# A change to a kernel

A Trainium2 kernel in Tile for eight cores. Each change is traced through the code before it is run; then its result is given, and at the end why.

## The inputs

From the reference program:

~~~python
D_MODEL = 1024
BATCH = 1
SEQ = 2048
DEPTH = 1
EXPAND = 2
D_INNER = EXPAND * D_MODEL
D_SB = D_INNER // 2
D_SSD = D_INNER - D_SB
SB_HEAD_DIM = 64
SB_HEADS = D_SB // SB_HEAD_DIM
SB_BLOCK = 128
SSD_HEAD_DIM = 64
SSD_HEADS = D_SSD // SSD_HEAD_DIM
SSD_GROUPS = 2
SSD_STATE = 128
SSD_CHUNK = 128
CONV_W = 4
CONV_DIM = D_SSD + 2 * SSD_GROUPS * SSD_STATE
D_IN_PROJ = 4 * D_SB + D_SSD + CONV_DIM + SSD_HEADS
EPS = 1e-6
kernel_name = "hymba_stickbreaking_ssd_layer"
_drawn_inputs = setup_float32
def setup_float32(seed: int = 0) -> dict:
    key = jax.random.key(0)
    ks = jax.random.split(key, 14)
    f32 = jnp.float32
    x = jax.random.normal(ks[0], (BATCH, SEQ, D_MODEL), f32)
    norm_w = 1.0 + 0.02 * jax.random.normal(ks[1], (DEPTH, D_MODEL), f32)
    w_in = jax.random.normal(ks[2], (DEPTH, D_MODEL, D_IN_PROJ), f32) * D_MODEL ** -0.5
    q_norm_w = 1.0 + 0.02 * jax.random.normal(ks[3], (DEPTH, SB_HEAD_DIM), f32)
    k_norm_w = 1.0 + 0.02 * jax.random.normal(ks[4], (DEPTH, SB_HEAD_DIM), f32)
    conv_w = jax.random.normal(ks[5], (DEPTH, CONV_W, CONV_DIM), f32) * CONV_W ** -0.5
    conv_b = 0.01 * jax.random.normal(ks[6], (DEPTH, CONV_DIM), f32)
    u = jax.random.uniform(ks[7], (DEPTH, SSD_HEADS), f32)
    dt0 = jnp.exp(u * (math.log(0.1) - math.log(0.001)) + math.log(0.001))
    dt_bias = dt0 + jnp.log(-jnp.expm1(-dt0))
    A_log = jnp.log(jax.random.uniform(ks[8], (DEPTH, SSD_HEADS), f32, minval=1.0, maxval=16.0))
    D_skip = 1.0 + 0.02 * jax.random.normal(ks[9], (DEPTH, SSD_HEADS), f32)
    sb_norm_w = 1.0 + 0.02 * jax.random.normal(ks[10], (DEPTH, D_SB), f32)
    ssd_norm_w = 1.0 + 0.02 * jax.random.normal(ks[11], (DEPTH, D_SSD), f32)
    w_out = jax.random.normal(ks[12], (DEPTH, D_INNER, D_MODEL), f32) * D_INNER ** -0.5
    return {"x": x, "norm_w": norm_w, "w_in": w_in, "q_norm_w": q_norm_w,
            "k_norm_w": k_norm_w, "conv_w": conv_w, "conv_b": conv_b,
            "dt_bias": dt_bias, "A_log": A_log, "D_skip": D_skip,
            "sb_norm_w": sb_norm_w, "ssd_norm_w": ssd_norm_w, "w_out": w_out}
def setup_float32(seed=0):
    import zlib
    import numpy as np
    out = dict(_drawn_inputs(seed))
    spreads = {}
    factors = {'q_norm_w': 8.0,
     'k_norm_w': 8.0,
     'conv_b': 7.279,
     'D_skip': 7.032,
     'sb_norm_w': 5.843,
     'ssd_norm_w': 5.686}
    for name, (base, spread) in spreads.items():
        noise = np.random.default_rng([zlib.crc32(name.encode()), seed]).standard_normal(out[name].shape)
        drawn = base * np.exp(spread * noise) if base else spread * noise
        out[name] = __import__('jax').numpy.asarray(drawn.astype(out[name].dtype))
    for name, factor in factors.items():
        out[name] = (out[name] * factor).astype(out[name].dtype)
    return out
def setup_inputs():
    return {k: jnp.asarray(v).astype(jnp.bfloat16) for k, v in setup_float32(0).items()}
~~~

## The kernel

This version passes the check below. Parts that the changes do not touch are left out, as marked.

~~~python
from concourse import bass, mybir
F32 = mybir.dt.float32
BF = mybir.dt.bfloat16
AF = mybir.ActivationFunctionType
ALU = mybir.AluOpType
AX = mybir.AxisListType
EPS = 1e-6
NEG = -29952.0
def input_shard_spec():
    return {}
def hi16(ap):
    names = " ".join("abcd"[i] for i in range(len(ap.shape) - 2))
    v = ap.bitcast(BF)
    return v.rearrange(f"p {names} (f two) -> p {names} f two", two=2)[..., 1]
def kernel(tc, ins, outs):
    nc = tc.nc
    x, w_in, w_out, out = ins["x"], ins["w_in"], ins["w_out"], outs[0]
    PS = bass.MemoryType.PSUM
    groups = [list(range(8))]
    pid = nc.sync.partition_id()
    pid_act = nc.scalar.partition_id()
    from contextlib import ExitStack
    es = ExitStack()
    with es, nc.allow_non_contiguous_dma(reason="small parameter loads"):
        cst = es.enter_context(tc.tile_pool(name="cst", bufs=1))
        per = es.enter_context(tc.tile_pool(name="per", bufs=1))
        ps = es.enter_context(tc.tile_pool(name="ps", bufs=1, space=PS))
        spp = es.enter_context(tc.tile_pool(name="spp", bufs=1))
        lat = spp
        def k2(name, shape, dt=F32):
            return spp.tile(shape, dt, name=name, tag="k2", bufs=8)
        def mmt(name, dt=F32, tag="mm", bufs=2):
            return ps.tile([128, 512 if dt == F32 else 1024], dt, name=name, tag=tag, bufs=bufs)
        st = per.tile([128, 2, 2, 1024], BF, name="st", tag="st", bufs=1)
        xo = st[:, 0]
        nc.sync.dma_start(out=xo[:, 0, :], in_=x[0, bass.ds(pid * 128, 128), :])
        nc.scalar.dma_start(out=xo[:, 1, :], in_=x[0, bass.ds(pid_act * 128 + 1024, 128), :])
        xr = per.tile([128, 2, 1024], BF, name="xr")
        ident = cst.tile([128, 128], BF, name="ident")
        nc.gpsimd.memset(ident[:], 0.0)
        nc.gpsimd.affine_select(out=ident[:], in_=ident[:], compare_op=ALU.not_equal, fill=1.0, base=0, pattern=[[-1, 128]], channel_multiplier=1)
        mhalf = cst.tile([128, 8], F32, name="mhalf")
        nc.vector.memset(mhalf[:], -0.5)
        nw = cst.tile([128, 8], BF, name="nw")
        nc.sync.dma_start(out=nw[:], in_=ins["norm_w"][0, :].rearrange("(k p) -> p k", p=128))
        W1 = per.tile([128, 8, 386], BF, name="W1", tag="W1", bufs=1)
        W2 = per.tile([128, 8, 256], BF, name="W2", tag="W2", bufs=1)
        W3 = per.tile([128, 8, 384], BF, name="W3", tag="W3", bufs=1)
        grp = pid // 4
        def wload(dst, off):
            n = dst.shape[2]
            return nc.sync.dma_start(out=dst, in_=w_in[0, :, bass.ds(off, n)].rearrange("(k p) c -> p k c", p=128))
        for s in range(3):
            wload(W1[:, :, s * 128:(s + 1) * 128], pid * 128 + s * 1024)
        wload(W1[:, :, 384:386], pid * 2 + 6656)
        qkw = cst.tile([128, 2], BF, name="qkw")
        hp = cst.tile([128, 3, 2], BF, name="hp")
        cw = cst.tile([128, 3, 5], BF, name="cw")
        onw = cst.tile([128, 16], BF, name="onw")
        def rsq(dst, src, scale, n):
            nc.gpsimd.tensor_scalar(out=dst, in0=src, scalar1=scale, scalar2=EPS, op0=ALU.mult, op1=ALU.add)
            nc.gpsimd.tensor_tensor(out=dst, in0=dst, in1=mhalf[:, 0:n], op=ALU.pow)
        def late_loads(behind):
            ld = []
            for h in range(2):
                ld.append(nc.sync.dma_start(out=qkw[h * 64:h * 64 + 64, 0:1], in_=ins["q_norm_w"][0, :].rearrange("(p o) -> p o", o=1)))
                ld.append(nc.sync.dma_start(out=qkw[h * 64:h * 64 + 64, 1:2], in_=ins["k_norm_w"][0, :].rearrange("(p o) -> p o", o=1)))
            for i, nm in enumerate(("dt_bias", "A_log", "D_skip")):
                ld.append(nc.sync.dma_start(out=hp[:, i, :], in_=ins[nm][0:1, bass.ds(pid * 2, 2)].to_broadcast([128, 2])))
            ld.append(wload(W3[:, :, 0:128], pid * 128 + 5120))
            ld.append(wload(W3[:, :, 128:256], grp * 128 + 6144))
            ld.append(wload(W3[:, :, 256:384], grp * 128 + 6400))
            for i, off in enumerate((pid * 128, grp * 128 + 1024, grp * 128 + 1280)):
                ld.append(nc.sync.dma_start(out=cw[:, i, 0:4], in_=ins["conv_w"][0, :, bass.ds(off, 128)].rearrange("w p -> p w")))
                ld.append(nc.sync.dma_start(out=cw[:, i, 4:5], in_=ins["conv_b"][0, bass.ds(off, 128)].rearrange("(p o) -> p o", o=1)))
            for s in range(2):
                ld.append(wload(W2[:, :, s * 128:(s + 1) * 128], pid * 128 + (3 + s) * 1024))
            for Q in range(4):
                ld.append(nc.sync.dma_start(out=xr[64 * (Q % 2):64 * (Q % 2) + 64, Q // 2, :], in_=x[0, bass.ds(pid * 64 + Q * 512, 64), :]))
            ld.append(nc.sync.dma_start(out=onw[:, 0:8], in_=ins["sb_norm_w"][0, :].rearrange("(k p) -> p k", p=128)))
            ld.append(nc.sync.dma_start(out=onw[:, 8:16], in_=ins["ssd_norm_w"][0, :].rearrange("(k p) -> p k", p=128)))
            for i in ld:
                tc.add_manual_dep(i.ins, behind.ins.name, mybir.DependencyInfo(mybir.DependencyClass.Sync, mybir.DependencyReason.DATA), reason="behind the all-gather")
        hT = [per.tile([128, 8, 8, 128], BF, name=f"hT{p}", tag="big", bufs=2) for p in range(2)]
        hown = [st[:, 1, p, :].rearrange("p (k t) -> p k t", k=8) for p in range(2)]
        for p in range(2):
            ssx = cst.tile([128, 1], F32, name=f"ssx{p}")
            hn = k2("hn", [128, 1024], BF)
            nc.scalar.activation(hn[:], xo[:, p, :], AF.Square, accum_out=ssx[:])
            rx = cst.tile([128, 1], F32, name=f"rx{p}")
            rsq(rx[:], ssx[:], 1.0 / 1024, 1)
            nc.vector.tensor_scalar(out=hn[:], in0=xo[:, p, :], scalar1=rx[:], scalar2=None, op0=ALU.mult)
            tpp = mmt("tpx", BF)
            for k in range(8):
                nc.tensor.transpose(tpp[:, k * 128:(k + 1) * 128], hn[:, k * 128:(k + 1) * 128], ident[:])
# ... lines 96 to 101 left out
        def h_tile(T, k):
            return hT[T // 8][:, T % 8, k, :]
        late_loads(hw)
        ones = cst.tile([128, 128], BF, name="ones")
        nc.vector.memset(ones[:], 1.0)
        nones = cst.tile([128, 128], BF, name="nones")
        nc.vector.memset(nones[:], -1.0)
        ntri = cst.tile([128, 128], BF, name="ntri")
        nc.gpsimd.affine_select(out=ntri[:], in_=nones[:], compare_op=ALU.is_gt, fill=0.0, base=0, pattern=[[-1, 128]], channel_multiplier=1)
        zero = cst.tile([128, 128], BF, name="zero")
        nc.vector.memset(zero[:], 0.0)
        sbmask = cst.tile([128, 128], BF, name="sbmask")
        nc.gpsimd.affine_select(out=sbmask[:], in_=zero[:], compare_op=ALU.is_gt, fill=NEG, base=0, pattern=[[1, 128]], channel_multiplier=-1)
        sdmask = cst.tile([128, 128], BF, name="sdmask")
        nc.gpsimd.affine_select(out=sdmask[:], in_=zero[:], compare_op=ALU.is_ge, fill=NEG, base=0, pattern=[[1, 128]], channel_multiplier=-1)
        onesf = cst.tile([128, 128], F32, name="onesf")
        nc.vector.memset(onesf[:], 1.0)
        triuf = cst.tile([128, 128], F32, name="triuf")
        nc.gpsimd.affine_select(out=triuf[:], in_=onesf[:], compare_op=ALU.is_ge, fill=0.0, base=0, pattern=[[1, 128]], channel_multiplier=-1)
        triu = cst.tile([128, 128], BF, name="triu")
        nc.vector.tensor_copy(triu[:], triuf[:])
        qz = [per.tile([128, 2048], BF, name=f"qz{h}") for h in range(2)]
        for h in range(2):
            nc.vector.memset(qz[h][64 - 64 * h:128 - 64 * h, :], 0.0)
        kT = per.tile([128, 2048], BF, name="kT")
        v = per.tile([128, 16, 128], BF, name="v")
        dtr = per.tile([128, 16, 2], F32, name="dtr")
        wqk = cst.tile([128, 1], F32, name="wqk")
        nc.vector.tensor_scalar(out=wqk[:], in0=qkw[:, 0:1], scalar1=qkw[:, 1:2], scalar2=0.125, op0=ALU.mult, op1=ALU.mult)
        def proj_qkv(T):
# ... lines 132 to 141 left out
            ss = cst.tile([128, 4], F32, name="ssq", tag="ssq", bufs=4)
            nc.vector.tensor_reduce(ss[:], sq, axis=AX.X, op=ALU.add)
            rq = cst.tile([128, 4], F32, name="rq", tag="rq", bufs=4)
            rsq(rq[:], ss[:], 1.0 / 64, 4)
            qn = spp.tile([128, 4, 64], BF, name="qn", tag="qn", bufs=3)
            nc.vector.tensor_tensor(out=qn[:], in0=raw, in1=rq[:].unsqueeze(2).to_broadcast([128, 4, 64]), op=ALU.mult)
            return qn
        def turn_qk(T, qn):
            tq = mmt("tq", BF, tag="tp", bufs=1)
            qf = qn[:].rearrange("p a b -> p (a b)")
            nc.tensor.transpose(tq[:, 0:128], qf[:, 0:128], ident[:])
            nc.tensor.transpose(tq[:, 128:256], qf[:, 128:256], ident[:])
            sl = slice(T * 128, T * 128 + 128)
            for h in range(2):
                hs = slice(64 * h, 64 * h + 64)
                nc.vector.tensor_scalar(out=qz[h][hs, sl], in0=tq[hs, 0:128], scalar1=wqk[hs, :], scalar2=None, op0=ALU.mult)
            nc.scalar.copy(kT[:, sl], tq[:, 128:256])
        xbc = [per.tile([128, 2048], BF, name=f"xbc{i}") for i in range(3)]
        cwf = cst.tile([128, 3, 5], F32, name="cwf")
# ... lines 161 to 163 left out
        U = {}
        def proj_xbc(i, q4):
            if q4 == 0:
                dgs[i] = spp.tile([128, 4, 128], BF, name="dg", tag="dg", bufs=2)
# ... lines 168 to 172 left out
            u = spp.tile([128, 516], BF, name="U", tag="U", bufs=3)
# ... lines 174 to 178 left out
            U[i, q4] = u
        def conv(i, q4):
            cv = mmt("cv")
            for t in range(4):
                nc.tensor.matmul(cv[:], lhsT=dgs[i][:, t, :], rhs=U[i, q4][:, t:t + 512], start=(t == 0), stop=(t == 3))
            nc.scalar.activation(xbc[i][:, 512 * q4:512 * q4 + 512], cv[:], AF.Identity, bias=cwf[:, i, 4:5], scale=0.5)
        zh = per.tile([128, 16, 256], BF, name="zh", tag="st", bufs=1)
        def proj_z(T):
            acc = mmt("pz")
            for k in range(8):
                nc.tensor.matmul(acc[:, 0:256], lhsT=h_tile(T, k), rhs=W2[:, k, :], start=(k == 0), stop=(k == 7))
            nc.vector.tensor_scalar(out=zh[:, T, :], in0=acc[:, 0:256], scalar1=0.5, scalar2=None, op0=ALU.mult)
        Et = {}
        def alloc_e(Q):
            if Q == 3:
                e3 = per.tile([128, 6, 2048], BF, name="e3", tag="e3", bufs=1)
            for J in range(Q + 1):
                for h in range(2):
                    if J == Q:
                        Et[Q, J, h] = per.tile([128, 1280], BF, name=f"E{Q}{J}{h}", tag="Ed", bufs=4)[:]
                    elif Q == 3:
                        Et[Q, J, h] = e3[:, 2 * J + h, :]
                    else:
                        Et[Q, J, h] = per.tile([128, 2048], BF, name=f"E{Q}{J}{h}", tag="Eo", bufs=4)[:]
        DOFF = [0, 512, 896, 1152]
        def evw(Q, J, h, b):
            if J == Q:
                return Et[Q, J, h][:, DOFF[b]:DOFF[b] + 512 - 128 * b], 128 * b
            return Et[Q, J, h][:, 512 * b:512 * b + 512], 0
        G = {}
        Yd = {}
        class Step:
            def __init__(self, u, Q, j1, h):
                self.u, self.Q, self.j1, self.h = u, Q, j1, h
                self.diag = j1 >= 4 * Q
                self.offs = [max(0, 128 * (j - 4 * Q)) for j in (j1, j1 - 1)]
            def first(self):
                S = spp.tile([128, 1024], F32, name="S", tag="S", bufs=4)
# ... lines 217 to 239 left out
                elif self.j1 > 1:
                    Y = k2("Y", [128, 512])
                    nc.gpsimd.tensor_tensor(out=Y[:], in0=self.S[0], in1=self.S[1], op=ALU.add)
                    self.out = Y[:]
            def grow(self, Y, S):
                n = S.shape[1]
                Y2 = k2("Y", [128, 512])
                nc.gpsimd.tensor_copy(Y2[:, 0:128], S[:, 0:128])
                nc.gpsimd.tensor_tensor(out=Y2[:, 128:n], in0=Y, in1=S[:, 128:n], op=ALU.add)
                return Y2[:, 0:n]
            def second(self):
                for a in range(2):
                    z, S, Y = self.z[a], self.S[a], self.Y[a]
                    n = S.shape[1]
                    nc.tensor.matmul(z[:, 0:n], lhsT=ntri[:], rhs=hi16(S), start=False, stop=True, skip_group_check=True)
                    if Y is not None:
                        nc.tensor.matmul(z[:, n - Y.shape[1]:n], lhsT=nones[:], rhs=hi16(Y), start=False, stop=True, skip_group_check=True)
                    j = self.j1 - a
                    nc.vector.tensor_tensor(out=evw(self.Q, j // 4, self.h, j % 4)[0], in0=z[:, 0:n], in1=S, op=ALU.subtract)
        def carry(Q, J, Ys):
            cs = mmt("cs", tag="cs", bufs=1)
            for h in range(2):
                for i in range(4):
                    nc.tensor.matmul(cs[:, h * 4 + i:h * 4 + i + 1], lhsT=hi16(Ys[h][:, i * 128:(i + 1) * 128]), rhs=ones[:, 0:1], start=True, stop=True)
            if J == 2 * Q:
                G[Q] = cst.tile([128, 6, 8], F32, name=f"R{Q}")
                nc.vector.tensor_copy(G[Q][:, J - 1, :], cs[:, 0:8])
            else:
                nc.vector.tensor_tensor(out=G[Q][:, J - 1, :], in0=cs[:, 0:8], in1=G[Q][:, J, :], op=ALU.add)
        def gates(Q):
            z4 = zh[:, 4 * Q:4 * Q + 4, :]
            th = k2("th", [128, 4, 256], BF)
            nc.scalar.activation(th[:], z4, AF.Tanh)
            nc.vector.scalar_tensor_tensor(out=z4, in0=th[:], scalar=1.0, in1=z4, op0=ALU.add, op1=ALU.mult)
        def silu_xbc(i, hf):
            xb = xbc[i][:, 1024 * hf:1024 * hf + 1024]
            th = k2("th", [128, 1024], BF)
            nc.scalar.activation(th[:], xb, AF.Tanh)
            nc.vector.scalar_tensor_tensor(out=xb, in0=th[:], scalar=1.0, in1=xb, op0=ALU.add, op1=ALU.mult)
        grecv = [[lat.tile([128, 8, 2, 64], BF, name=f"gr{i}{p}") for p in range(2)] for i in range(2)]
        def exchange(i, Q, gsend):
            dst = grecv[i][Q // 2][:, :, Q % 2, :]
            with tc.collective(replica_groups=groups, shared_outs=[dst], sems=1) as cc:
                (rs,) = cc.sems
                inc = cc.remote_dma_broadcast_einops(dst, gsend[:], remote_sem=rs, rearrange="R p S f -> S p R f")
                cc.wait_inc(rs, inc, acquire=[dst])
        def send4(i, g, Q):
            tp = mmt("tg", BF, tag="tp", bufs=1)
            for a in range(4):
                nc.tensor.transpose(tp[:, a * 128:(a + 1) * 128], g[:, a, :], ident[:])
            gsend = lat.tile([128, 8, 64], BF, name="gs", tag="gs", bufs=2)
            nc.vector.tensor_copy(gsend[:].rearrange("p a b -> p (a b)"), tp[:, 0:512])
            exchange(i, Q, gsend)
        oacc, Gq = {}, {}
        def exp_g(Q):
            if Q > 0:
                Gq[Q] = cst.tile([128, 6, 2, 4], F32, name=f"G{Q}")
                nc.scalar.activation(Gq[Q][:, 0:2 * Q].rearrange("p a b c -> p (a b c)"), G[Q][:, 0:2 * Q, :].rearrange("p a b -> p (a b)"), AF.Exp, scale=-1.0)
        def exp_e(Q, J, h):
            E = Et[Q, J, h]
            nc.scalar.activation(E, E, AF.Exp)
        def pv(Q, J, half):
            o = mmt("o")
            ov = o[:].rearrange("p (i h d) -> p i h d", i=4, h=2)
            for i in range(4):
                for h in range(2):
                    bs = [b for b in half if J < Q or b <= i]
                    for n, b in enumerate(bs):
                        e, off = evw(Q, J, h, b)
                        nc.tensor.matmul(ov[:, i, h, :], lhsT=e[:, i * 128 - off:i * 128 - off + 128], rhs=v[:, 4 * J + b, 64 * h:64 * h + 64],
                                         start=(n == 0), stop=(n == len(bs) - 1))
            if J == Q:
                oacc[Q] = lat.tile([128, 4, 2, 64], F32, name="oacc", tag="oacc", bufs=2)
                nc.vector.tensor_copy(oacc[Q][:], ov)
            else:
                acc = oacc[Q]
                tmp = k2("otmp", [128, 4, 2, 64])
                gb = Gq[Q][:, 2 * J + half[0] // 2, :, :].rearrange("p h i -> p i h").unsqueeze(3).to_broadcast([128, 4, 2, 64])
                nc.vector.tensor_tensor(out=tmp[:], in0=ov, in1=gb, op=ALU.mult)
                nc.gpsimd.tensor_tensor(out=acc[:], in0=acc[:], in1=tmp[:], op=ALU.add)
        def pv_list(Q):
            r = [(0.9, lambda: pv(Q, Q, (0, 1, 2, 3)))]
            for J in range(Q - 1, -1, -1):
                for half in ((2, 3), (0, 1)):
                    r.append((0.6, lambda J=J, half=half: pv(Q, J, half)))
            return r
        def attn_end(Q):
            g = lat.tile([128, 4, 128], BF, name="gsb", tag="gb", bufs=1)
            nc.vector.tensor_tensor(out=g[:], in0=oacc[Q][:].rearrange("p i h d -> p i (h d)"), in1=zh[:, 4 * Q:4 * Q + 4, 0:128], op=ALU.mult)
            return lambda: send4(0, g, Q)
        dts = per.tile([128, 32], F32, name="dts")
        ab = cst.tile([128, 2], F32, name="ab")
        dtb = dts[:].rearrange("p (a b) -> p a b", b=2)
        dA = lat.tile([128, 16, 2], F32, name="dA")
        dAh = lat.tile([128, 32], BF, name="dAh")
        dAl = lat.tile([128, 32], BF, name="dAl")
        acs = lat.tile([128, 32], F32, name="acs")
        ea = lat.tile([128, 16, 2], F32, name="ea")
        de = lat.tile([128, 16, 2], F32, name="de")
        dec = lat.tile([128, 16, 2], F32, name="dec")
        diagD = cst.tile([128, 128], BF, name="diagD")
        state = lat.tile([128, 128], F32, name="state")
        fl = lambda t: t[:].rearrange("p a b -> p (a b)")
        def ssd_setup():
            nc.scalar.activation(ab[:], hp[:, 1, :], AF.Exp)
            nab = cst.tile([128, 2], F32, name="nab")
            nc.vector.tensor_scalar(out=nab[:], in0=ab[:], scalar1=-1.0, scalar2=None, op0=ALU.mult)
            nc.vector.tensor_tensor(out=dA[:], in0=dtb, in1=nab[:].unsqueeze(1).to_broadcast([128, 16, 2]), op=ALU.mult)
            nc.vector.tensor_copy(dAh[:], fl(dA))
            nc.vector.tensor_tensor(out=dAl[:], in0=fl(dA), in1=dAh[:], op=ALU.subtract)
            a1 = mmt("a1", tag="cs", bufs=1)
            nc.tensor.matmul(a1[:, 0:32], lhsT=triuf[:], rhs=fl(dA), start=True, stop=True)
            a2 = mmt("a2")
            nc.tensor.matmul(a2[:, 0:32], lhsT=onesf[:], rhs=fl(dA), start=True, stop=True)
            nc.vector.tensor_copy(acs[:], a1[:, 0:32])
            dd = lat.tile([128, 32], F32, name="dd")
            nc.vector.tensor_tensor(out=dd[:], in0=a2[:, 0:32], in1=acs[:], op=ALU.subtract)
            nc.scalar.activation(fl(de), dd[:], AF.Exp)
            nc.scalar.activation(fl(ea), acs[:], AF.Exp)
            nc.scalar.activation(fl(dec), a2[:, 0:32], AF.Exp)
            for h in range(2):
                hsl = slice(64 * h, 64 * h + 64)
                nc.vector.tensor_scalar(out=diagD[:, hsl], in0=ident[:, hsl], scalar1=hp[:, 2, h:h + 1], scalar2=None, op0=ALU.mult)
            nc.vector.memset(state[:], 0.0)
        Lt, wts, xds = {}, {}, {}
        La = [per.tile([128, 4, 2, 2, 128], BF, name=f"L{i}", tag=f"W{1 + 2 * i}", bufs=1) for i in range(0)]
        def ssd_seg(p2):
            c2 = 2 * p2
            if p2 % 4 == 0:
                La.append(per.tile([128, 4, 2, 2, 128], BF, name=f"L{p2 // 4}", tag=("W1", "W3")[p2 // 4], bufs=1))
            ar = mmt("ar")
            for a in range(4):
                ch = c2 * 2 + a
                sl = ar[:, a * 128:(a + 1) * 128]
                nc.tensor.matmul(sl, lhsT=dAh[:, ch:ch + 1].to_broadcast([128, 128]), rhs=triu[:], start=True, stop=False)
                nc.tensor.matmul(sl, lhsT=dAl[:, ch:ch + 1].to_broadcast([128, 128]), rhs=triu[:], start=False, stop=False)
                nc.tensor.matmul(sl, lhsT=ident[:], rhs=sdmask[:], start=False, stop=True)
            seg = k2("seg", [128, 4, 128])
            nc.vector.tensor_tensor(out=seg[:], in0=ar[:].rearrange("p (a t) -> p a t", a=4), in1=acs[:, c2 * 2:c2 * 2 + 4].unsqueeze(2).to_broadcast([128, 4, 128]), op=ALU.subtract)
            Lt[p2] = La[p2 // 4][:, p2 % 4], seg
        def ssd_exp(p2):
            L, seg = Lt[p2]
            nc.scalar.activation(L.rearrange("p c h t -> p (c h t)"), seg[:].rearrange("p a t -> p (a t)"), AF.Exp)
        def ssd_a(p2):
            cb = mmt("cb")
            for a in range(2):
                cs = slice((2 * p2 + a) * 128, (2 * p2 + a) * 128 + 128)
                nc.tensor.matmul(cb[:, a * 128:a * 128 + 128], lhsT=xbc[1][:, cs], rhs=xbc[2][:, cs], start=True, stop=True)
            wt = lat.tile([128, 2, 2, 128], BF, name="wt", tag="wt", bufs=2)
            cbs = lat.tile([128, 2, 128], BF, name="cbs", tag="cbs", bufs=2)
            nc.scalar.copy(cbs[:].rearrange("p c t -> p (c t)"), cb[:, 0:256])
            nc.vector.tensor_tensor(out=wt[:], in0=cbs[:].unsqueeze(2).to_broadcast([128, 2, 2, 128]), in1=Lt[p2][0], op=ALU.mult)
            tp = mmt("tx", BF, tag="tp", bufs=1)
            for a in range(2):
                cs = slice((2 * p2 + a) * 128, (2 * p2 + a) * 128 + 128)
                nc.tensor.transpose(tp[:, a * 128:a * 128 + 128], xbc[0][:, cs], ident[:])
                nc.tensor.transpose(tp[:, 256 + a * 128:384 + a * 128], xbc[1][:, cs], ident[:])
            dt2 = dtb[:, 2 * p2:2 * p2 + 2, :].rearrange("p a b -> p (a b)").unsqueeze(2).to_broadcast([128, 4, 64])
            de2 = de[:, 2 * p2:2 * p2 + 2, :].rearrange("p a b -> p (a b)").unsqueeze(2).to_broadcast([128, 4, 64])
            xdt = lat.tile([128, 4, 64], BF, name="xdt", tag="xdt", bufs=2)
            nc.vector.tensor_tensor(out=xdt[:], in0=tp[:, 0:256].rearrange("p (h d) -> p h d", d=64), in1=dt2, op=ALU.mult)
            bt = lat.tile([128, 256], BF, name="bt", tag="bt", bufs=2)
            nc.scalar.copy(bt[:], tp[:, 256:512])
            xde = lat.tile([128, 4, 64], BF, name="xde", tag="xde", bufs=2)
            nc.gpsimd.tensor_tensor(out=xde[:], in0=xdt[:], in1=de2, op=ALU.mult)
            wts[p2] = wt, xdt, bt, xde
        gss = {}
        def ssd_b(p2):
            wt, xdt, bt, xde = wts[p2]
            yy = mmt("yy")
            yd, yo = yy[:, 0:256], yy[:, 256:512]
            for a in range(2):
                c = 2 * p2 + a
                cs = slice(c * 128, c * 128 + 128)
                y = yd[:, a * 128:a * 128 + 128]
                nc.tensor.matmul(y, lhsT=xbc[0][:, cs], rhs=diagD[:], start=True, stop=True)
                for h in range(2):
                    nc.tensor.matmul(y[:, 64 * h:64 * h + 64], lhsT=wt[:, a, h, :], rhs=xdt[:, 2 * a + h, :], start=False, stop=True, skip_group_check=True)
            st = mmt("st", tag="cs", bufs=1)
            for a in range(2):
                if 2 * p2 + a < 15:
                    nc.tensor.matmul(st[:, a * 128:a * 128 + 128], lhsT=bt[:, a * 128:a * 128 + 128], rhs=xde[:, 2 * a:2 * a + 2, :].rearrange("p h d -> p (h d)"), start=True, stop=True)
            for a in range(2):
                c = 2 * p2 + a
                stb = lat.tile([128, 128], BF, name="stb", tag="stb", bufs=4)
                nc.scalar.copy(stb[:], state[:])
                cs = slice(c * 128, c * 128 + 128)
                nc.tensor.matmul(yo[:, a * 128:a * 128 + 128], lhsT=xbc[2][:, cs], rhs=stb[:], start=True, stop=True)
                if c < 15:
                    for h in range(2):
                        hsl = slice(64 * h, 64 * h + 64)
                        nc.vector.scalar_tensor_tensor(out=state[:, hsl], in0=state[:, hsl], scalar=dec[:, c, h:h + 1], in1=st[:, a * 128 + 64 * h:a * 128 + 64 * h + 64], op0=ALU.mult, op1=ALU.add)
            c2 = 2 * p2
            y1 = k2("y1", [128, 4, 64])
            y1f = y1[:].rearrange("p a d -> p (a d)")
            nc.vector.tensor_tensor(out=y1[:], in0=yo.rearrange("p (a d) -> p a d", d=64), in1=ea[:, c2:c2 + 2, :].rearrange("p a b -> p (a b)").unsqueeze(2).to_broadcast([128, 4, 64]), op=ALU.mult)
            nc.vector.tensor_tensor(out=y1f, in0=yd, in1=y1f, op=ALU.add)
            Q, half = divmod(p2, 2)
            if half == 0:
                gss[Q] = lat.tile([128, 4, 128], BF, name="gssd", tag="g", bufs=2)
            g = gss[Q][:, 2 * half:2 * half + 2, :]
            nc.gpsimd.tensor_tensor(out=g, in0=y1f.rearrange("p (a b) -> p a b", a=2), in1=zh[:, c2:c2 + 2, 128:256], op=ALU.mult)
        wo = [None, None]
        onwf = cst.tile([128, 16], F32, name="onwf")
        nc.vector.tensor_copy(onwf[:], onw[:])
        def load_wo():
            for i in range(2):
                wo[i] = per.tile([128, 8, 1024], BF, name=f"wo{i}", tag="big", bufs=2)
            for m in (*range(8, 16), *range(8)):
                w = wo[m // 8][:, m % 8, :]
                nc.sync.dma_start(out=w, in_=w_out[0, m * 128:(m + 1) * 128, :])
        def scale_wo(m):
            w = wo[m // 8][:, m % 8, :]
            nc.scalar.activation(w, w, AF.Copy, scale=onwf[:, m:m + 1])
        def rnorm(i, p):
            sq = k2("sqg", [128, 8, 2, 64], BF)
            nc.vector.tensor_tensor(out=sq[:], in0=grecv[i][p][:], in1=grecv[i][p][:], op=ALU.mult)
            sp = mmt("ssg", tag="cs", bufs=1)
            for s in range(8):
                nc.tensor.matmul(sp[:, 0:1], lhsT=sq[:, s, :, :], rhs=ones[:, 0:1], start=(s == 0), stop=(s == 7))
            ss = cst.tile([128, 1], F32, name=f"ss{i}{p}")
            nc.vector.tensor_copy(ss[:], sp[:, 0:1])
            r = cst.tile([128, 1], F32, name=f"r{i}{p}")
            rsq(r[:], ss[:], 1.0 / 1024, 1)
            return r
        def rnorm_q(Q):
# ... lines 466 to 472 left out
            r = cst.tile([128, 1], F32, name=f"rq{Q}")
# ... lines 474 to 477 left out
        def share(ob, Q0, nq, ns):
            q0 = Q0 % 2
            ofull = per.tile([128, 8, 1024], BF, name="ofull", tag="e3", bufs=1) if Q0 not in shared else shared[Q0]
            shared[Q0] = ofull
            P = slice(64 * q0, 64 * q0 + 64 * nq)
            dst = ofull[P, :, ns]
            with tc.collective(replica_groups=groups, shared_outs=[dst], sems=1) as cc:
                (rs,) = cc.sems
                inc = cc.remote_dma_broadcast_einops(dst, ob[P, ns], remote_sem=rs, repeat="R p f -> S p R f")
                cc.wait_inc(rs, inc, acquire=[dst])
            for q in range(nq):
                Q = Q0 + q
                hs = slice(64 * (q0 + q), 64 * (q0 + q) + 64)
                nc.sync.dma_start(out=out[0, Q * 512:Q * 512 + 512, ns].rearrange("(s t) d -> t s d", t=64), in_=ofull[hs, :, ns])
        shared = {}
        NS = [slice(0, 512), slice(512, 1024)]
        def half_ssd(p):
            r = rnorm(1, p)
            t = per.tile([128, 1024], F32, name=f"ot{p}", tag=f"W{3 - p}", bufs=1)
            for ns in NS:
                op = mmt("op", tag="mm", bufs=2)
                for s in range(8):
                    nc.tensor.matmul(op[:], lhsT=grecv[1][p][:, s, :, :], rhs=wo[1][:, s, ns], start=(s == 0), stop=(s == 7))
                nc.vector.scalar_tensor_tensor(out=t[:, ns], in0=op[:], scalar=r[:], in1=xr[:, p, ns], op0=ALU.mult, op1=ALU.add)
            return t
        def half_sb(p, t):
            r = rnorm(0, p)
            ob = obs[:, p, :]
            for ns in NS:
                op = mmt("op", tag="mm", bufs=2)
                for s in range(8):
                    nc.tensor.matmul(op[:], lhsT=grecv[0][p][:, s, :, :], rhs=wo[0][:, s, ns], start=(s == 0), stop=(s == 7))
                nc.vector.scalar_tensor_tensor(out=ob[:, ns], in0=op[:], scalar=r[:], in1=t[:, ns], op0=ALU.mult, op1=ALU.add)
            share(ob, 2 * p, 2, slice(0, 1024))
        def half_sb_q(Q, t, ob):
            p, q = divmod(Q, 2)
            hs = slice(64 * q, 64 * q + 64)
            r = rnorm_q(Q)
            for ns in NS:
                op = mmt("op", tag="mm", bufs=2)
                for s in range(8):
                    nc.tensor.matmul(op[hs, :], lhsT=grecv[0][p][:, s, q, :], rhs=wo[0][:, s, ns], start=(s == 0), stop=(s == 7))
                nc.vector.scalar_tensor_tensor(out=ob[hs, ns], in0=op[hs, :], scalar=r[hs, :], in1=t[hs, ns], op0=ALU.mult, op1=ALU.add)
                share(ob, Q, 1, ns)
        fill = []
        credit = [0.0]
        tq_wait, cv_wait = [], []
        def pull(budget):
            credit[0] += budget
            while fill and credit[0] > 0:
                c, f = fill.pop(0)
                f()
                credit[0] -= c
            credit[0] = min(credit[0], 0.0)
        def drain():
            while fill:
                fill.pop(0)[1]()
            credit[0] = 0.0
        def qkv_piece(T):
            tq_wait.append((T, proj_qkv(T)))
            if len(tq_wait) > 2:
                turn_qk(*tq_wait.pop(0))
        def turn_next():
            if tq_wait:
                turn_qk(*tq_wait.pop(0))
        def xbc_piece(i, q4):
            proj_xbc(i, q4)
            if cv_wait:
                fill.insert(0, (1.05, lambda c=cv_wait.pop(0): conv(*c)))
            cv_wait.append((i, q4))
        u0 = [0]
        STEP = 1.9
        def attend(Q):
            alloc_e(Q)
            steps = []
            for j1 in range(4 * Q + 3, 0, -2):
                for h in range(2):
                    steps.append(Step(u0[0], Q, j1, h))
                    u0[0] += 1
            steps[0].first()
            pend = None
            for u, sp in enumerate(steps):
                pull(STEP)
                if u + 1 < len(steps):
                    steps[u + 1].first()
                sp.second()
                if pend:
                    carry(*pend)
                    pend = None
                J = sp.j1 // 2
                if sp.h == 1 and 0 < J <= 2 * Q:
                    pend = (Q, J, [steps[u - 1].out, sp.out])
            if pend:
                carry(*pend)
        def exps(Q, J):
            for h in range(2):
                exp_e(Q, J, h)
                pull(1.15 if J == Q else 1.8)
        with tc.manual_schedule(engines={mybir.EngineType.PE, mybir.EngineType.Activation}):
            def turns(T1):
                while tq_wait and tq_wait[0][0] <= T1:
                    turn_next()
            def do(c, f):
                fill.append((c, f))
            for T in range(6):
                qkv_piece(T)
            for T in range(6, 10):
                do(1.7, lambda T=T: qkv_piece(T))
            attend(0)
            drain()
            for T in range(10, 14):
                qkv_piece(T)
            turns(11)
            for T in range(14, 16):
                do(1.7, lambda T=T: qkv_piece(T))
            for T in range(16):
                do(1.06, lambda T=T: proj_z(T))
                if T in (1, 3):
                    do(0.15, turn_next)
            attend(2)
            drain()
            nc.scalar.activation(dts[:], dtr[:].rearrange("p a b -> p (a b)"), AF.Softplus)
            for i in range(3):
                for q4 in range(4):
                    do(2.1, lambda c=(i, q4): xbc_piece(*c))
            fill.append((1.05, lambda: conv(*cv_wait.pop(0))))
            exps(0, 0)
            exp_g(2)
            for J in (2, 1, 0):
                exps(2, J)
            for Q in range(4):
                gates(Q)
                pull(0.95)
            ends = {}
            tail = [(0.9, lambda: pv(0, 0, (0, 1, 2, 3)))] + pv_list(2)
            tail.append((0.0, lambda: ends.update({0: attn_end(0)})))
            rest = fill[:]
            del fill[:]
            while rest or tail:
                if rest:
                    fill.append(rest.pop(0))
                if tail:
                    fill.append(tail.pop(0))
            do(0.3, lambda: ends[0]())
            do(0.0, lambda: ends.update({2: attn_end(2)}))
            do(0.3, lambda: ends[2]())
            attend(3)
            drain()
            load_wo()
            for i in (1, 2, 0):
                silu_xbc(i, 0)
            ssd_setup()
            for p2 in range(4):
                ssd_seg(p2)
            exp_g(3)
            pvs = pv_list(3)
            exps(3, 3)
            for p2 in range(4):
                ssd_exp(p2)
            for i in (1, 2, 0):
                silu_xbc(i, 1)
            for p2 in range(4, 8):
                ssd_seg(p2)
            do(*pvs.pop(0))
            for p2 in range(4):
                do(0.55, lambda p2=p2: ssd_a(p2))
                if p2 > 0:
                    do(0.75, lambda p2=p2: ssd_b(p2 - 1))
            do(0.3, lambda: send4(1, gss[0], 0))
            for J in (2, 1, 0):
                exps(3, J)
                if J == 2:
                    for p2 in range(4, 8):
                        ssd_exp(p2)
                fill[0:0] = [pvs.pop(0), pvs.pop(0)]
            do(0.0, lambda: ends.update({3: attn_end(3)}))
            for p2 in range(4, 8):
                do(0.55, lambda p2=p2: ssd_a(p2))
                do(0.75, lambda p2=p2: ssd_b(p2 - 1))
                if p2 == 4:
                    do(0.3, lambda: ends[3]())
                if p2 % 2 == 1:
                    do(0.3, lambda p2=p2: send4(1, gss[p2 // 2 - 1], p2 // 2 - 1))
                for m in range(4 * (p2 - 4), 4 * (p2 - 4) + 4):
                    do(0.0, lambda m=(m + 8) % 16: scale_wo(m))
            do(0.75, lambda: ssd_b(7))
            do(0.3, lambda: send4(1, gss[3], 3))
            ts = {}
            do(4.5, lambda: ts.update({0: half_ssd(0)}))
            attend(1)
            exp_g(1)
            pvs = pv_list(1)
            exps(1, 1)
            fill.insert(0, pvs.pop(0))
            exps(1, 0)
            fill[0:0] = pvs
            drain()
            attn_end(1)()
            ts[1] = half_ssd(1)
            obs = per.tile([128, 2, 1024], BF, name="obs", tag="W1", bufs=1)
            half_sb(1, ts[1])
            half_sb_q(0, ts[0], obs[:, 0, :])
            half_sb_q(1, ts[0], obs[:, 0, :])
~~~

## The check

Each version is built for the chip and then run in the instruction-level simulator with its race detector on. The run must end, and the outputs must be finite and agree with the reference within bounds. A version can fail by a data race, a semaphore race, a deadlock, NaN or inf, wrong values, a read of memory that it has not written, or a refusal by the build. The simulator fills memory that was never written with NaN and refuses most reads of bytes that still belong to an earlier tile. Tile gives a tile its slot at its first write; tiles of one tag take their slots in the order in which the code first writes them, while other ready work may be reordered; a deadlock over slots is found when the kernel is built.

## Change 1, to the kernel above

~~~diff
--- before.py
+++ after.py
@@ -28,7 +28,7 @@
         spp = es.enter_context(tc.tile_pool(name="spp", bufs=1))
         lat = spp
         def k2(name, shape, dt=F32):
-            return spp.tile(shape, dt, name=name, tag="k2", bufs=8)
+            return spp.tile(shape, dt, name=name, tag="k2", bufs=7)
         def mmt(name, dt=F32, tag="mm", bufs=2):
             return ps.tile([128, 512 if dt == F32 else 1024], dt, name=name, tag=tag, bufs=bufs)
         st = per.tile([128, 2, 2, 1024], BF, name="st", tag="st", bufs=1)
@@ -366,7 +366,7 @@
         def ssd_seg(p2):
             c2 = 2 * p2
             if p2 % 4 == 0:
-                La.append(per.tile([128, 4, 2, 2, 128], BF, name=f"L{p2 // 4}", tag=("W1", "W3")[p2 // 4], bufs=1))
+                La.append(per.tile([128, 4, 2, 2, 128], BF, name=f"L{p2 // 4}", tag=("W1", "W2")[p2 // 4], bufs=1))
             ar = mmt("ar")
             for a in range(4):
                 ch = c2 * 2 + a
@@ -385,8 +385,8 @@
             for a in range(2):
                 cs = slice((2 * p2 + a) * 128, (2 * p2 + a) * 128 + 128)
                 nc.tensor.matmul(cb[:, a * 128:a * 128 + 128], lhsT=xbc[1][:, cs], rhs=xbc[2][:, cs], start=True, stop=True)
-            wt = lat.tile([128, 2, 2, 128], BF, name="wt", tag="wt", bufs=2)
-            cbs = lat.tile([128, 2, 128], BF, name="cbs", tag="cbs", bufs=2)
+            wt = lat.tile([128, 2, 2, 128], BF, name="wt", tag="wt", bufs=3)
+            cbs = lat.tile([128, 2, 128], BF, name="cbs", tag="cbs", bufs=1)
             nc.scalar.copy(cbs[:].rearrange("p c t -> p (c t)"), cb[:, 0:256])
             nc.vector.tensor_tensor(out=wt[:], in0=cbs[:].unsqueeze(2).to_broadcast([128, 2, 2, 128]), in1=Lt[p2][0], op=ALU.mult)
             tp = mmt("tx", BF, tag="tp", bufs=1)
@@ -396,7 +396,7 @@
                 nc.tensor.transpose(tp[:, 256 + a * 128:384 + a * 128], xbc[1][:, cs], ident[:])
             dt2 = dtb[:, 2 * p2:2 * p2 + 2, :].rearrange("p a b -> p (a b)").unsqueeze(2).to_broadcast([128, 4, 64])
             de2 = de[:, 2 * p2:2 * p2 + 2, :].rearrange("p a b -> p (a b)").unsqueeze(2).to_broadcast([128, 4, 64])
-            xdt = lat.tile([128, 4, 64], BF, name="xdt", tag="xdt", bufs=2)
+            xdt = lat.tile([128, 4, 64], BF, name="xdt", tag="xdt", bufs=3)
             nc.vector.tensor_tensor(out=xdt[:], in0=tp[:, 0:256].rearrange("p (h d) -> p h d", d=64), in1=dt2, op=ALU.mult)
             bt = lat.tile([128, 256], BF, name="bt", tag="bt", bufs=2)
             nc.scalar.copy(bt[:], tp[:, 256:512])
@@ -404,6 +404,22 @@
             nc.gpsimd.tensor_tensor(out=xde[:], in0=xdt[:], in1=de2, op=ALU.mult)
             wts[p2] = wt, xdt, bt, xde
         gss = {}
+        stbs = {}
+        def ssd_s(p2):
+            wt, xdt, bt, xde = wts[p2]
+            st = mmt("st", tag="cs", bufs=1)
+            for a in range(2):
+                if 2 * p2 + a < 15:
+                    nc.tensor.matmul(st[:, a * 128:a * 128 + 128], lhsT=bt[:, a * 128:a * 128 + 128], rhs=xde[:, 2 * a:2 * a + 2, :].rearrange("p h d -> p (h d)"), start=True, stop=True)
+            for a in range(2):
+                c = 2 * p2 + a
+                stb = lat.tile([128, 128], BF, name="stb", tag="stb", bufs=6)
+                nc.vector.tensor_copy(stb[:], state[:])
+                stbs[c] = stb
+                if c < 15:
+                    for h in range(2):
+                        hsl = slice(64 * h, 64 * h + 64)
+                        nc.vector.scalar_tensor_tensor(out=state[:, hsl], in0=state[:, hsl], scalar=dec[:, c, h:h + 1], in1=st[:, a * 128 + 64 * h:a * 128 + 64 * h + 64], op0=ALU.mult, op1=ALU.add)
         def ssd_b(p2):
             wt, xdt, bt, xde = wts[p2]
             yy = mmt("yy")
@@ -415,20 +431,7 @@
                 nc.tensor.matmul(y, lhsT=xbc[0][:, cs], rhs=diagD[:], start=True, stop=True)
                 for h in range(2):
                     nc.tensor.matmul(y[:, 64 * h:64 * h + 64], lhsT=wt[:, a, h, :], rhs=xdt[:, 2 * a + h, :], start=False, stop=True, skip_group_check=True)
-            st = mmt("st", tag="cs", bufs=1)
-            for a in range(2):
-                if 2 * p2 + a < 15:
-                    nc.tensor.matmul(st[:, a * 128:a * 128 + 128], lhsT=bt[:, a * 128:a * 128 + 128], rhs=xde[:, 2 * a:2 * a + 2, :].rearrange("p h d -> p (h d)"), start=True, stop=True)
-            for a in range(2):
-                c = 2 * p2 + a
-                stb = lat.tile([128, 128], BF, name="stb", tag="stb", bufs=4)
-                nc.scalar.copy(stb[:], state[:])
-                cs = slice(c * 128, c * 128 + 128)
-                nc.tensor.matmul(yo[:, a * 128:a * 128 + 128], lhsT=xbc[2][:, cs], rhs=stb[:], start=True, stop=True)
-                if c < 15:
-                    for h in range(2):
-                        hsl = slice(64 * h, 64 * h + 64)
-                        nc.vector.scalar_tensor_tensor(out=state[:, hsl], in0=state[:, hsl], scalar=dec[:, c, h:h + 1], in1=st[:, a * 128 + 64 * h:a * 128 + 64 * h + 64], op0=ALU.mult, op1=ALU.add)
+                nc.tensor.matmul(yo[:, a * 128:a * 128 + 128], lhsT=xbc[2][:, cs], rhs=stbs[c][:], start=True, stop=True)
             c2 = 2 * p2
             y1 = k2("y1", [128, 4, 64])
             y1f = y1[:].rearrange("p a d -> p (a d)")
@@ -502,7 +505,7 @@
             return t
         def half_sb(p, t):
             r = rnorm(0, p)
-            ob = obs[:, p, :]
+            ob = ob_[0][:, p, :]
             for ns in NS:
                 op = mmt("op", tag="mm", bufs=2)
                 for s in range(8):
@@ -588,82 +591,106 @@
             for T in range(10, 14):
                 qkv_piece(T)
             turns(11)
+            xb = [(2.1, lambda c=(i, q4): xbc_piece(*c)) for i in range(3) for q4 in range(4)]
             for T in range(14, 16):
                 do(1.7, lambda T=T: qkv_piece(T))
-            for T in range(16):
+            for T in range(8):
                 do(1.06, lambda T=T: proj_z(T))
                 if T in (1, 3):
                     do(0.15, turn_next)
+            fill += xb[:4]
             attend(2)
+            while tq_wait:
+                fill.pop(0)[1]()
+            nc.scalar.activation(dts[:], dtr[:].rearrange("p a b -> p (a b)"), AF.Softplus)
+            fill += xb[4:]
+            exps(0, 0)
+            ssd_setup()
+            exps(2, 2)
+            exp_g(2)
+            ends = {}
+            pvs = [(0.9, lambda: pv(0, 0, (0, 1, 2, 3)))] + pv_list(2)
+            fill[0:0] = [pvs.pop(0), pvs.pop(0)]
+            for p2 in range(2):
+                ssd_seg(p2)
+            for J in (1, 0):
+                exps(2, J)
+                for p2 in range(4 - 2 * J, 6 - 2 * J):
+                    ssd_seg(p2)
+                for p2 in range(2 - 2 * J, 4 - 2 * J):
+                    ssd_exp(p2)
+                    pull(0.5)
+                fill[0:0] = [pvs.pop(0), pvs.pop(0)]
+            for p2 in range(6, 8):
+                ssd_seg(p2)
+            for p2 in range(4, 8):
+                ssd_exp(p2)
+                pull(0.5)
+            for Q in range(2):
+                gates(Q)
+                pull(0.9)
+            fill.append((0.0, lambda: ends.update({0: attn_end(0)})))
+            fill.append((0.0, lambda: 0))
+            attend(3)
+            ends[0]() if 0 in ends else None
             drain()
-            nc.scalar.activation(dts[:], dtr[:].rearrange("p a b -> p (a b)"), AF.Softplus)
-            for i in range(3):
-                for q4 in range(4):
-                    do(2.1, lambda c=(i, q4): xbc_piece(*c))
             fill.append((1.05, lambda: conv(*cv_wait.pop(0))))
-            exps(0, 0)
-            exp_g(2)
-            for J in (2, 1, 0):
-                exps(2, J)
-            for Q in range(4):
-                gates(Q)
-                pull(0.95)
-            ends = {}
-            tail = [(0.9, lambda: pv(0, 0, (0, 1, 2, 3)))] + pv_list(2)
-            tail.append((0.0, lambda: ends.update({0: attn_end(0)})))
-            rest = fill[:]
-            del fill[:]
-            while rest or tail:
-                if rest:
-                    fill.append(rest.pop(0))
-                if tail:
-                    fill.append(tail.pop(0))
-            do(0.3, lambda: ends[0]())
-            do(0.0, lambda: ends.update({2: attn_end(2)}))
-            do(0.3, lambda: ends[2]())
-            attend(3)
             drain()
-            load_wo()
+            pvs = pv_list(3)
             for i in (1, 2, 0):
                 silu_xbc(i, 0)
-            ssd_setup()
-            for p2 in range(4):
-                ssd_seg(p2)
+            for T in range(8, 16):
+                do(1.06, lambda T=T: proj_z(T))
+            pull(2.0)
             exp_g(3)
-            pvs = pv_list(3)
             exps(3, 3)
-            for p2 in range(4):
-                ssd_exp(p2)
             for i in (1, 2, 0):
                 silu_xbc(i, 1)
-            for p2 in range(4, 8):
-                ssd_seg(p2)
+                pull(0.9)
             do(*pvs.pop(0))
-            for p2 in range(4):
-                do(0.55, lambda p2=p2: ssd_a(p2))
+            order = []
+            for p2 in range(8):
+                order.append((0.55, lambda p2=p2: ssd_a(p2)))
                 if p2 > 0:
-                    do(0.75, lambda p2=p2: ssd_b(p2 - 1))
-            do(0.3, lambda: send4(1, gss[0], 0))
+                    order.append((0.15, lambda p2=p2: ssd_s(p2 - 1)))
+                if p2 > 1:
+                    order.append((0.6, lambda p2=p2: ssd_b(p2 - 2)))
+                    if p2 % 2 == 1:
+                        order.append((0.3, lambda p2=p2: send4(1, gss[p2 // 2 - 1], p2 // 2 - 1)))
+            order.append((0.15, lambda: ssd_s(7)))
+            order.append((0.6, lambda: ssd_b(6)))
+            order.append((0.6, lambda: ssd_b(7)))
+            order.append((0.3, lambda: send4(1, gss[3], 3)))
+            fill += order[:8]
+            order = order[8:]
             for J in (2, 1, 0):
                 exps(3, J)
-                if J == 2:
-                    for p2 in range(4, 8):
-                        ssd_exp(p2)
+                if J > 0:
+                    gates(J + 1)
+                    pull(0.9)
                 fill[0:0] = [pvs.pop(0), pvs.pop(0)]
+                fill += order[:5]
+                order = order[5:]
+            load_wo()
+            fill += order[:2]
+            do(0.0, lambda: ends.update({2: attn_end(2)}))
+            fill += order[2:4]
+            do(0.3, lambda: ends[2]())
             do(0.0, lambda: ends.update({3: attn_end(3)}))
-            for p2 in range(4, 8):
-                do(0.55, lambda p2=p2: ssd_a(p2))
-                do(0.75, lambda p2=p2: ssd_b(p2 - 1))
-                if p2 == 4:
-                    do(0.3, lambda: ends[3]())
-                if p2 % 2 == 1:
-                    do(0.3, lambda p2=p2: send4(1, gss[p2 // 2 - 1], p2 // 2 - 1))
-                for m in range(4 * (p2 - 4), 4 * (p2 - 4) + 4):
-                    do(0.0, lambda m=(m + 8) % 16: scale_wo(m))
-            do(0.75, lambda: ssd_b(7))
-            do(0.3, lambda: send4(1, gss[3], 3))
-            ts = {}
+            fill += order[4:6]
+            do(0.3, lambda: ends[3]())
+            fill += order[6:]
+            for m in range(16):
+                do(0.0, lambda m=(m + 8) % 16: scale_wo(m))
+                do(0.2, lambda: 0)
+            ts, ob_ = {}, {}
+            def alloc_ob():
+                ob_[0] = per.tile([128, 2, 1024], BF, name="obs", tag="W1", bufs=1)
             do(4.5, lambda: ts.update({0: half_ssd(0)}))
+            do(4.5, lambda: ts.update({1: half_ssd(1)}))
+            do(0.0, alloc_ob)
+            do(4.5, lambda: half_sb(1, ts[1]))
+            do(4.5, lambda: half_sb_q(0, ts[0], ob_[0][:, 0, :]))
             attend(1)
             exp_g(1)
             pvs = pv_list(1)
@@ -671,10 +698,8 @@
             fill.insert(0, pvs.pop(0))
             exps(1, 0)
             fill[0:0] = pvs
+            while len(fill) > 1:
+                fill.pop(0)[1]()
+            attn_end(1)()
             drain()
-            attn_end(1)()
-            ts[1] = half_ssd(1)
-            obs = per.tile([128, 2, 1024], BF, name="obs", tag="W1", bufs=1)
-            half_sb(1, ts[1])
-            half_sb_q(0, ts[0], obs[:, 0, :])
-            half_sb_q(1, ts[0], obs[:, 0, :])
+            half_sb_q(1, ts[0], ob_[0][:, 0, :])
~~~

### Trace

**1. The diff, hunk by hunk.**
- `k2` goes from 8 to 7 slots.
- `ssd_seg`: the second mask tile `L1` moves from tag `"W3"` to tag `"W2"` (`bufs=1`).
- `ssd_a`: `wt` 2 to 3, `cbs` 2 to 1, `xdt` 2 to 3.
- New `ssd_s`: the state matmuls (`cs` bank), `stb` (now 6 slots, copied on the vector engine) and the update of `state`, all out of `ssd_b`. `ssd_b` reads `stbs[c]`.
- `half_sb` reads `ob_[0]`.
- The schedule: `proj_z` is split into T 0..7 and T 8..15. `ssd_setup`, `ssd_seg` and `ssd_exp` move ahead of `attend(3)`. The SSD pieces are staggered, and the output halves are queued ahead of `attend(1)`.

**2. Space.** Slots of `k2` are 2048 bytes, so one fewer saves 2048. `wt` adds 1024, `xdt` 512 and `stb` 512, while `cbs` gives back 512. The net is 512 bytes less. `L1` is 4·2·2·128·2 = 4096 bytes, and `W2` is 8·256·2 = 4096, so the slot does not grow.

**3. Slot counts of the staggered SSD.** The order is a0, a1, s0, a2, s1, b0, a3, s2, b1, send4(0), and so on. When a(p) writes, b(p-2) is still to come, so `wt` and `xdt` of p, p-1 and p-2 are live: three, with three slots. `bt` and `xde` are last read in s(p-1) after a(p): two, with two slots. `stb` before b(p-2) holds chunks of p-2 and p-1: four, with six slots. In the tail, s7 precedes b6 and b7, so chunks 12..15 are live, again four. These counts agree.

**4. Names in `ssd_b`.** The loop still defines `c` and `cs` above the new `yo` matmul, and `stbs[c]` is written by `ssd_s(p2)`, which precedes `ssd_b(p2)` in `order`. The `stb` copy is issued before the two updates of `state`, so chunk c reads the state before its own contribution, as before. Both operands of that copy are SBUF, legal for the vector engine.

**5. The `order` slices.** Lengths are 1+2+3+4+3+4+3+4 = 24, plus 4, which is 28. Taken are 8, then 3×5, leaving 5; slices `[:2]`, `[2:4]`, `[4:6]` and `[6:]` cover these. b4 is entry 19, added after `gates(2)` has been issued in the J = 1 trip. No entry is lost.

**6. Turn and conv bookkeeping.** After T = 13, `tq_wait` holds 12 and 13. Pieces 14 and 15 turn those, and the two `turn_next` entries turn 14 and 15, so `while tq_wait` has an end. Each `xbc_piece` puts the previous conv at the front of `fill`; after the drain one conv remains, and `fill.append((1.05, lambda: conv(*cv_wait.pop(0))))` takes it after `attend(3)`.

**7. `W1` under `L0`.** Is `W1` still wanted when `ssd_exp(0)` first writes `L0`? The lines of `proj_qkv` are left out, but every piece T ≤ 15 has been issued by the end of `while tq_wait`, ahead of the softplus of `dtr`. Nothing printed reads `W1` afterwards, so this slot is free in time.

**8. `W2` under `L1`.** Who reads `W2`, and when? `proj_z(T)` has `rhs=W2[:, k, :]` for k 0..7. T = 0..7 are queued before `attend(2)`. T = 8..15 are queued by `for T in range(8, 16)`, which stands after `attend(3)`, both drains and `silu_xbc(i, 0)`.

`L1` is allocated in `ssd_seg(4)`, in the J = 0 trip, and that call does not write it: it writes only `seg`. The first write is `nc.scalar.activation(L.rearrange(...), seg..., AF.Exp)` in `ssd_exp(4)`, from `for p2 in range(4, 8): ssd_exp(p2)`, before `gates(0)` and before `attend(3)`.

With `bufs=1`, the `W2` slot passes to `L1` only once all accessors of the old tile are done, the last being the k = 7 matmul of `proj_z(15)`. So `ssd_exp(4)` on the scalar engine waits for `proj_z(15)` on the tensor engine.

**9. Can `proj_z(15)` run without the scalar engine passing `ssd_exp(4)`?** Both engines are in `tc.manual_schedule(engines={PE, Activation})`, so they keep the written order. ScalarE is strict FIFO by the Trainium skill's PSUM page, and its tensor engine page has matmuls in program order, so neither can skip ahead.

Written scalar order: `ssd_exp(4)`, ..., the activations of `attend(3)`, the last conv's `nc.scalar.activation(xbc[i]..., cv[:], ...)`, the `Tanh` of `silu_xbc`. Written tensor order: `attend(3)`, the last conv's four matmuls into `cv`, `proj_z(8)` through `proj_z(15)`.

`cv` and `acc` in `proj_z` both come from `mmt` with tag `mm`, two slots. `proj_z(8)` needs one of them, but the last two convs ahead of it already fill both, and each slot frees only after the scalar activation that reads its `cv`. Those activations stand behind `ssd_exp(4)`: by the credit, the last `xbc_piece` calls come after it too.

The cycle closes: `ssd_exp(4)` → release of `W2` → `proj_z(15)` → `proj_z(8)` → slots of the two `cv` tiles → conv activations → `ssd_exp(4)`.

Could the last conv run earlier? No: step 6 shows that one conv always remains until after `attend(3)`, whatever the credit. Part of `Step.first` is left out, and the cycle does not need it.

**10. Does any reordering escape?** Other engines may be reordered, but all edges of the cycle lie on the two ordered queues, the single `W2` slot and the two `mm` slots. The old code gave `L1` tag `"W3"` and issued `ssd_exp(4)` only after all of `proj_z` and `proj_xbc`. Here the new tag and the late `proj_z` half contradict each other.

**11. Remaining places.** `ot0` takes `W3`, free after the xbc projections; `ot1` takes `W2` after `L1`; `obs` takes `W1` after `L0`. `load_wo` takes tag `big` after all `proj_z` are issued: the pulls 2.0 + 2.3 + 2.7 + 3.6 exceed 8·1.06 before `gates(3)`. `ends[0]` is reached within the 30.4 of `attend(3)`. No earlier fault shows.

**12. Weighing.** One fault is certain on every schedule: the first write of `L1` waits for reads of `W2` that stand behind it. It needs no data and is met when slots are assigned, so the forecast is a deadlock over slots, found while the kernel is built.

Verdict before the run: it deadlocks (chance of passing: 4 in 100).

### Result

The version deadlocked.

~~~text
concourse.bass_interp.DeadlockException: Deadlock detected!
Tile wo1_2390 (needed by I-2391, InstDMACopy from kernel.py::453) is waiting for a slot of tag 'big' of pool 'per' (bufs=2); all of that tag's slots are held by hT0_134, hT1_135.
Tile L1_1384 (needed by I-1459, InstActivation from kernel.py::382) is waiting for a slot of tag 'W2' of pool 'per' (bufs=1); all of that tag's slots are held by W2_124.
Tile pc_1535 (needed by I-1536, InstMatmult from kernel.py::172) is waiting for a slot of tag 'mm' of pool 'ps' (bufs=2); all of that tag's slots are held by cv_1506, o_1486.
If the tiles on a line above must be live at the same time, raise bufs= for their tag or give some of them another tag.
Core 0, ins I-1460, InstActivation from kernel.py::382 deadlocked waiting for instruction I-1459, InstActivation from kernel.py::382 to start in instruction I-1460
Core 0, ins I-1461, InstActivation from kernel.py::382 deadlocked waiting for instruction I-1460, InstActivation from kernel.py::382 to start in instruction I-1461
Core 0, ins I-1484, InstActivation from kernel.py::272 deadlocked waiting for instruction I-1462, InstActivation from kernel.py::382 to start in instruction I-1484
Core 0, ins I-1485, InstTensorScalarPtr from kernel.py::273 deadlocked waiting for instruction I-1484, InstActivation from kernel.py::272 to complete in instruction I-1485
Core 0, ins I-1504, InstTensorTensor from kernel.py::318 deadlocked waiting for instruction I-1484, InstActivation from kernel.py::272 to start in instruction I-1504
Core 0, ins I-1505, InstTensorTensor from kernel.py::319 deadlocked waiting for instruction I-1504, InstTensorTensor from kernel.py::318 to complete in instruction I-1505
Core 0, ins I-1511, InstActivation from kernel.py::184 deadlocked waiting for instruction I-1484, InstActivation from kernel.py::272 to start in instruction I-1511
[cut]
~~~

## Trying a fix

Steps 8 and 9 found it: `L1_1384` waits for `W2_124`, `pc_1535` for `cv_1506` and `o_1486`, and `wo1_2390` for the `hT` tiles. The late `range(8, 16)` loop set it off. Queue all `proj_z` before `attend(2)`; `W3` is also read too late.

~~~diff
--- before.py
+++ after.py
@@ -595,5 +595,5 @@
             for T in range(14, 16):
                 do(1.7, lambda T=T: qkv_piece(T))
-            for T in range(8):
+            for T in range(16):
                 do(1.06, lambda T=T: proj_z(T))
                 if T in (1, 3):
@@ -640,6 +640,4 @@
             for i in (1, 2, 0):
                 silu_xbc(i, 0)
-            for T in range(8, 16):
-                do(1.06, lambda T=T: proj_z(T))
             pull(2.0)
             exp_g(3)
~~~

Turns and `proj_z` cost 20.66 against 22.8 pulled in `attend(2)`, so every `W2` read precedes `ssd_exp(4)`. The queue through `attn_end(0)` costs 61.61 against 70.8 pulled, so `ends[0]` exists. From `attend(1)` on, 23.4 stands before the last `half_sb_q(0)` against 21.1, so both final `pv` pieces still run. No tile grows. Seven `k2` slots and the early output halves remain the risk, hidden so far. Chance of passing: 80 in 100.

The patched version passed the check.

The run confirms the cure in the simulator: the late `W2` readers now stand before the first write of `L1` (the patched version was not run on a chip). It gives up the split of `proj_z`: T = 8 to 15 no longer fills the stretch after `attend(3)`, and `pull(2.0)` finds nothing queued. Moving `ssd_exp(4)` to `ssd_exp(7)` behind the late `proj_z` calls might serve instead; that is untested. The remark about `W3` rests on left-out lines of `proj_xbc`.

## Why change 1 failed

The deciding rule, a one-slot tag passing on only after its old tile's last reader, is Tile's release rule: the check says when a slot is taken, and the message shows the old weights still holding theirs. Before the change `L1` had `"W3"`, and its first write was issued after `attend(3)`, behind every queued `proj_z` and `proj_xbc`. The written order of PE and Activation then matched the order of the slots.

On a chip. The build stops while the instructions are being ordered, so no program exists and nothing reaches a chip.

The trace in hindsight. The forecast was right. Steps 8 to 10 decided it: late `W2` readers, early `L1` write, two ordered queues. The message stops PE earlier than step 9's chain, likely at a left-out projection ahead of `proj_z(8)`. There too the `mm` slots close the cycle: both are held, by `cv_1506` and `o_1486`, whose readers wait behind `ssd_exp(4)`.

Step 8's "it writes only `seg`" is not exact: `ssd_seg` also writes the PSUM tile `ar`, which does not change the argument about `L1`.

Step 11's "No earlier fault shows" rested on credit sums and on an unseen part of `first`. Steps 7 and 9 name left-out lines. The patched version keeps the `k2`, `cbs` and staggered SSD hunks, so its pass settles those doubts for the simulator.

To carry over. When a new tile takes over the slot of an old one, or the old tile's readers are moved later, compare the first write with the last read in the written order of the manually scheduled engines. If the write stands first, look for any path by which that read waits for the writing engine; here PSUM slots give it.
